# A change to a kernel

A Trainium2 kernel in Tile. Each change is traced through the code before it is run; then its result is given, and at the end why.

## The inputs

From the reference program:

~~~python
D_MODEL = 1024
BATCH = 1
SEQ = 256
DEPTH = 1
HEAD_DIM = 64
HEADS_PER_GROUP = 8
ATTN_GROUPS = ((128, 1), (512, 4), (2048, 16))
N_GROUPS = len(ATTN_GROUPS)
N_ATTN_HEADS = N_GROUPS * HEADS_PER_GROUP
ATTN_WIDTH = HEADS_PER_GROUP * HEAD_DIM
QKV_WIDTH = N_GROUPS * 3 * ATTN_WIDTH
BLOCK = 128
POOL_WINDOWS = (2, 4, 8, 16)
POOL_GROUPS = len(POOL_WINDOWS)
POOL_WIDTH = D_MODEL // 2
PGW = POOL_WIDTH // POOL_GROUPS
NUM_BUCKETS = 32
MAX_DISTANCE = 2048
EPS = 1e-6
SPLIT_SIZES = (QKV_WIDTH, ATTN_WIDTH, POOL_WIDTH, POOL_WIDTH, D_MODEL, D_MODEL)
SPLIT_POINTS = (QKV_WIDTH,
                QKV_WIDTH + ATTN_WIDTH,
                QKV_WIDTH + ATTN_WIDTH + POOL_WIDTH,
                QKV_WIDTH + ATTN_WIDTH + 2 * POOL_WIDTH,
                QKV_WIDTH + ATTN_WIDTH + 2 * POOL_WIDTH + D_MODEL)
IN_WIDTH = QKV_WIDTH + ATTN_WIDTH + 2 * POOL_WIDTH + 2 * D_MODEL
DEPTH_2 = 2
GRID_W = 64
CTX_LEN = 256
MIX_HALF = D_MODEL // 2
RET_HEADS = 4
def setup_inputs(seed=0):
    out = dict(first_inputs(seed))
    for name, value in second_inputs(seed + 1).items():
        if name != "x":
            out[name + "_2"] = value
    return out
def setup_inputs(seed=0):
    import zlib
    import numpy as np
    out = dict(_drawn_inputs(seed))
    spreads = {}
    factors = {'norm_g': 3.026,
     'b_ada': 8.0,
     'ev_gla_gk_b_2': 8.0,
     'ev_gla_norm_g_2': 28.425,
     'od_sink_2': 35.451}
    for name, (base, spread) in spreads.items():
        noise = np.random.default_rng([zlib.crc32(name.encode()), seed]).standard_normal(out[name].shape)
        drawn = base * np.exp(spread * noise) if base else spread * noise
        out[name] = __import__('jax').numpy.asarray(drawn.astype(out[name].dtype))
    for name, factor in factors.items():
        out[name] = (out[name] * factor).astype(out[name].dtype)
    return out
~~~

## The kernel

This version passes the check below. Parts that the changes do not touch are left out, as marked.

~~~python
import math
from contextlib import ExitStack, nullcontext
import numpy as np
import concourse.bass as bass
import concourse.tile as tile
from concourse import mybir
from concourse.masks import make_identity
F32 = mybir.dt.float32
F32R = mybir.dt.float32r
U32 = mybir.dt.uint32
AF = mybir.ActivationFunctionType
ALU = mybir.AluOpType
AX = mybir.AxisListType
PSUM = bass.MemoryType.PSUM
DRAM = bass.MemoryType.DRAM
P = 128
D = 1024
S = 256
KC = D // P
NEG = -1.0e30
EPS = 1e-6
def _consts():
# ... lines 23 to 48 left out
    same = (i[:, None] // 64) == (i[None, :] // 64)
# ... lines 50 to 53 left out
    half = 32
# ... lines 55 to 69 left out
    def __init__(self, *tiles):
        self.tiles = tiles
    def __getitem__(self, ix):
        p, k, *rest = ix
        i = (k.start if isinstance(k, slice) else k) // 4
        k = slice(k.start - 4 * i, k.stop - 4 * i) if isinstance(k, slice) else k - 4 * i
        return self.tiles[i][(p, k, *rest)]
def bcast_rows(ap, n=P):
    return bass.AP(tensor=ap.tensor, offset=ap.offset, ap=[[0, n]] + [list(x) for x in ap.ap][-1:])
def body(tc, a, cst, out):
    nc = tc.nc
    with ExitStack() as ctx:
        const = ctx.enter_context(tc.tile_pool(name="const", bufs=1))
        wpool = ctx.enter_context(tc.tile_pool(name="wpool", bufs=5))
        small = ctx.enter_context(tc.tile_pool(name="small", bufs=6))
        dram = ctx.enter_context(tc.tile_pool(name="dram", bufs=1, space=DRAM))
        psum = ctx.enter_context(tc.tile_pool(name="psum", bufs=8, space=PSUM))
        def bank(tag):
            return psum.tile([P, 512], F32, tag=tag, name=tag, bufs={"mm": 3, "S": 2, "T": 2, "O": 1}[tag])
        def split(hi, lo, src):
            nc.scalar.copy(hi, src)
            queued["split"] = nc.vector.tensor_sub(lo, src, hi.bitcast(F32)).ins
        fillers = []
        def fill(n):
            for _ in range(n):
                if fillers and next(fillers[0], "end") == "end":
                    fillers.pop(0)
        rate = [0]
        queued = {}
        def fill_behind():
            if rate[0] and queued:
                with tc.issue_after(queued["load"]), tc.issue_after(queued["lo"]):
                    fill(rate[0])
        def wload(src, k, n):
            raw = wpool.tile([P, 1024], F32, tag="raw", name="raw", bufs=4)
            queued["load"] = nc.sync.dma_start(raw.rearrange("p (k n) -> p k n", k=k), src).ins
            hi = wpool.tile([P, 1024], F32R, tag="whi", name="whi")
            lo = wpool.tile([P, 1024], F32R, tag="wlo", name="wlo")
            nc.scalar.copy(hi, raw)
            queued["lo"] = nc.vector.tensor_sub(lo, raw, hi.bitcast(F32)).ins
            return hi.rearrange("p (k n) -> p k n", k=k), lo.rearrange("p (k n) -> p k n", k=k)
        def w_a(w, col, nk=KC):
            ts = []
            for k0 in range(0, nk, 4):
                hi, lo = wload(w[k0 * P:(k0 + 4) * P, col:col + 256].rearrange("(k p) n -> p k n", p=P), 4, 256)
                ts += [(hi[:, k], lo[:, k]) for k in range(4)]
            fill_behind()
            return ts
        def w_b(w, col, nk=KC):
            ts = []
            for k0 in range(0, nk, 2):
                hi, lo = wload(w[k0 * P:(k0 + 2) * P, col:col + 512].rearrange("(k p) n -> p k n", p=P), 2, 512)
                ts += [(hi[:, k], lo[:, k]) for k in range(2)]
            fill_behind()
            return ts
        def mm3(o, lhs, rhs, first, last):
            (lh, ll), (rh, rl) = lhs, rhs
            nc.tensor.matmul(o, lh, rh, start=first, stop=False)
            nc.tensor.matmul(o, lh, rl, start=False, stop=False)
            queued["mm"] = nc.tensor.matmul(o, ll, rh, start=False, stop=last).ins
        def col_part(o, ws, j, xs_):
            for k, (wh, wl) in enumerate(ws):
                mm3(o, (wh[:, j * P:(j + 1) * P], wl[:, j * P:(j + 1) * P]), xs_[k], k == 0, k == len(ws) - 1)
        def gemm_a(w, col, xs_):
            ws = w_a(w, col, len(xs_))
            o = bank("mm").rearrange("p (j n) -> p j n", j=2)
            for j in range(2):
                col_part(o[:, j, :], ws, j, xs_)
            return o
        def gemm_b(ws, xh, xl, t):
            n = ws[0][0].shape[-1]
            o = bank("mm")[:, :n]
            for k, w in enumerate(ws):
                mm3(o, (xh[:, k, t * P:(t + 1) * P], xl[:, k, t * P:(t + 1) * P]), w, k == 0, k == len(ws) - 1)
            return o
        def ks(hi, lo, n, t0=0, t1=None):
            return [(hi[:, k, t0:t1], lo[:, k, t0:t1]) for k in range(n)]
        def halves(hi, lo):
            return ks(hi, lo, KC), ks(hi, lo, KC, 0, S), ks(hi, lo, KC, S, 512)
        ident = const.tile([P, P], F32, tag="ident", name="ident")
        neghalf = const.tile([P, 8], F32, tag="neghalf", name="neghalf")
        def transpose(o, i, n=P):
            return nc.tensor.transpose(o, i, ident[:n, :n])
        def rsqrt(v, n):
            y = small.tile([P, n], F32, tag="rs_y", name="rs_y")
            queued["rs"] = nc.gpsimd.tensor_tensor(y, v, neghalf[:, :n], op=ALU.pow).ins
            return y
        cv = const.tile([P, 3, KC], F32, tag="cv", name="cv")
# ... lines 158 to 160 left out
        cst_a = const.tile([P, KC, 32], F32, tag="cst_a", name="cst_a")
        cst_m = const.tile([P, KC, 32], F32, tag="cst_m", name="cst_m")
# ... lines 163 to 165 left out
        sel = const.tile([P, 2, 32], F32, tag="sel", name="sel")
# ... lines 167 to 171 left out
        xs = const.tile([P, 2, D], F32, tag="xs", name="xs")
        for t in range(2):
            nc.sync.dma_start(xs[:, t, :], a["x"][0, t * P:(t + 1) * P, :])
        main = ctx.enter_context(tc.tile_pool(name="main", bufs=1))
        slot = lambda tag, name, shape, dt=F32: main.tile(shape, dt, tag=tag, name=name)
        tmp = lambda shape, name: main.tile(shape, F32, tag="t2", name=name, bufs=4)
        b1 = ctx.enter_context(ExitStack())
        p1t = b1.enter_context(tc.tile_pool(name="p1t", bufs=2))
        def quad(pool, rpool, key, w, col, b, stat, vecs, n=512, rows=""):
            bias = pool.tile([P, n], F32, tag="mvb", name="mvb", bufs=1)
# ... lines 182 to 187 left out
            def product():
                k, raws_ = todo.pop(0)
                for j in range(4):
                    raw = raws_[j * n // 1024]
                    nc.tensor.matmul(acc[32 * j:32 * j + 32, :n], stat[:, k, :], raw[:, j * n % 1024:j * n % 1024 + n], start=k == 0, stop=k == KC - 1)
            for k in range(KC):
                raws_ = []
                for h in range(n // 256):
                    raw = pool.tile([P, 1024], F32, tag="mvraw", name="mvraw", bufs=4)
# ... lines 197 to 205 left out
            r = rpool.tile([P, n], F32, tag="R" + key, name="R" + key, bufs=1) if rpool else tmp([P, n], "R" + key)
            nc.vector.tensor_add(r, acc[:, :n], bias)
            R[key] = r
            if rows:
                rd = dram.tile([vecs, 4 * n], F32, tag="rd" + rows, name="rd" + rows)
# ... lines 211 to 214 left out
        def summed(pool, res, key, w, col, b, stat, vecs, rows=False, name="", accs=None):
            n = D // 4
            r = pool.tile([P, n], F32, tag="mvb", name="mvb", bufs=1)
# ... lines 218 to 220 left out
            if not isinstance(accs, list):
                accs = [pool.tile([P, D], F32, tag=accs or "mva", name="mva", bufs=2) for _ in range(vecs)]
            wv = w.rearrange("(p k) n -> p k n", k=KC)
            for k in range(KC):
                raw = pool.tile([P, D], F32, tag="mvraw", name="mvraw", bufs=4 if pool is p1t else 3)
# ... lines 226 to 237 left out
            if rows:
                rd = dram.tile([vecs, D], F32, tag="rd" + key, name="rd" + key)
# ... lines 240 to 245 left out
        def to_cols(r, name, tag="T"):
            pt = bank(tag)
            n = r.shape[-1] // P
            for c in range(n):
                transpose(pt[:, c * P:(c + 1) * P], r[:, c * P:(c + 1) * P])
            cols = const.tile([P, 4, n, 2], F32, tag=name, name=name)
            nc.vector.tensor_copy(cols, pt[:, :n * P].rearrange("p (c j r) -> p j c r", j=4, r=32)[:, :, :, 0:2])
            return cols.rearrange("p j c m -> p (j c) m")
        def to_rows(g, key, vec, at):
            nc.gpsimd.dma_start(g, bcast_rows(RD[key][vec, at:at + D]))
        def mod_cols(name, lng, lnb, sc, sh, vec):
            A = const.tile([P, KC], F32, tag=name + "A", name=name + "A")
            if lng is None:
                nc.vector.tensor_scalar_add(A, sc[:, :, vec], 1.0)
            else:
                nc.vector.scalar_tensor_tensor(A, sc[:, :, vec], 1.0, gcol[:, :, lng], op0=ALU.add, op1=ALU.mult)
            if lnb is None:
                return A, sh[:, :, vec]
            B = const.tile([P, KC], F32, tag=name + "B", name=name + "B")
            nc.vector.scalar_tensor_tensor(B, sc[:, :, vec], 1.0, gcol[:, :, lnb], op0=ALU.add, op1=ALU.mult)
            nc.vector.tensor_add(B, B, sh[:, :, vec])
            return A, B
        def modulate(z, cols, dst, t0):
            A, B = cols
            for c in range(0, KC, 4):
                pt = bank("T")
                hf = tmp([P, 4, P], "hf")
                for i in range(4):
                    transpose(pt[:, i * P:(i + 1) * P], z[:, (c + i) * P:(c + i + 1) * P])
                for i in range(4):
                    queued["hf"] = nc.scalar.activation(hf[:, i, :], pt[:, i * P:(i + 1) * P], AF.Identity, scale=A[:, c + i:c + i + 1],
                                                        bias=B[:, c + i:c + i + 1]).ins
                hi, lo = (t[:, c:c + 4, t0:t0 + P] for t in dst)
                nc.vector.tensor_copy(hi, hf)
                queued["mod"] = nc.vector.tensor_sub(lo, hf, hi.bitcast(F32)).ins
        def rms_rows(x, pool):
            sq = pool.tile([P, D], F32, tag="sq", name="sq")
            ss = small.tile([P, 1], F32, tag="ss", name="ss")
            nc.scalar.activation(sq, x, AF.Square, accum_out=ss)
            v = small.tile([P, 1], F32, tag="v", name="v")
            nc.vector.tensor_scalar(v, ss, 1.0 / D, EPS, op0=ALU.mult, op1=ALU.add)
            return rsqrt(v, 1)
        def ln_stats(r, half, st=None):
            st = st or small.tile([P, 2, 6], F32, tag="st", name="st")
            nc.vector.bn_stats(st[:, half, :], r[:, 512 * half:512 * half + 512])
            return st
        def ln_scale(st):
            mv = small.tile([P, 2], F32, tag="mvst", name="mvst")
            nc.vector.bn_aggr(mv, st.rearrange("p a b -> p (a b)"))
            v = small.tile([P, 1], F32, tag="v", name="v")
            nc.vector.tensor_scalar_add(v, mv[:, 1:2], 1e-5)
            return mv[:, 0:1], rsqrt(v, 1)
        def ln_norm(r, st):
            mu, rs = ln_scale(st)
            nc.vector.tensor_scalar(r, r, mu, rs, op0=ALU.subtract, op1=ALU.mult)
        R, RD = {}, {}
# ... lines 302 to 308 left out
        gcol = const.tile([P, KC, 11], F32, tag="gcol", name="gcol")
        def gains(srcs, at):
            rows = p1t.tile([32, D], F32, tag="sq", name="rows")
            nc.gpsimd.memset(rows, 0.0)
            n = 0
            for src in srcs:
                (nc.gpsimd if at else nc.scalar).dma_start(rows[n:n + src.shape[0], 0:src.shape[1]], src)
                n += src.shape[0]
            pr = bank("mm")
            for c in range(KC):
                transpose(pr[:, c * 32:(c + 1) * 32], rows[:, c * P:(c + 1) * P], 32)
            nc.vector.tensor_copy(gcol[:, :, at:at + n], pr[:, 0:256].rearrange("p (c r) -> p c r", r=32)[:, :, 0:n])
        gains([a["norm_g"]], 0)
        xT = [bank(t) for t in "TTSS"]
        for t in range(2):
            nc.vector.tensor_scalar_mul(xn[:, t, :], xs[:, t, :], rms_rows(xs[:, t, :], p1t))
            for c in range(KC):
                queued["xT"] = transpose(xT[c // 2][:, S * (c % 2) + P * t:S * (c % 2) + P * t + P], xn[:, t, c * P:(c + 1) * P]).ins
        rs0 = queued["rs"]
        xTs = [p1t.tile([P, 512], F32, tag=t, name="xT") for t in ("B", "B", "pr", "pr")]
        for p in range(4):
            nc.scalar.copy(xTs[p], xT[p])
        rawt = lambda tag: [p1t.tile([P, D], F32, tag=tag, name=tag, bufs={"PT": 2, "mvraw": 4}[tag]) for _ in range(2)]
        raws = [h1a[:, i] for i in range(4)] + [qba[:, i] for i in range(3)] + [A0a[:, 3], h0a[:, 0], h0a[:, 1], h0r[:, 0], h0r[:, 1]] + rawt("PT") + rawt("mvraw")
        wa, ba = a["w_ada"][0], a["b_ada"][0]
        wav = wa.rearrange("(p k) n -> p k n", k=KC)
        bias1 = p1t.tile([P, 512], F32, tag="mvb", name="mvb1", bufs=1)
# ... lines 336 to 338 left out
        def shift_scale(p, half):
# ... lines 340 to 344 left out
            for rs, kk, c0, n in todo:
                for raw, at in zip(rs, (c0, D + c0)):
                    with tc.issue_after(queued["load"]) if "load" in queued else nullcontext():
                        nc.sync.dma_start(raw.rearrange("p (k n) -> p k n", n=n), wav[:, kk, at:at + n])
                with tc.issue_after(queued["xT"]):
                    for k in range(kk.start, kk.stop):
                        for j in range(4):
# ... lines 352 to 356 left out
        A1 = const.tile([P, KC], F32, tag="A1", name="A1")
        w_in = a["w_in"][0]
        first = [bank(t) for t in ("mm", "mm", "mm", "T", "S", "S")]
        def features(p, half=None):
            cols = to_cols(shift_scale(p, half), "c_ada", "O")
            j0, j1 = (0, 2) if half is None else (half, half + 1)
            cs = slice(2 * p + j0, 2 * p + j1)
            nc.vector.scalar_tensor_tensor(A1[:, cs], cols[:, 2 + j0:2 + j1, 0], 1.0, gcol[:, cs, 0], op0=ALU.add, op1=ALU.mult)
            hf = tmp([P, 2, S], "hf")
            for i in range(j0, j1):
                queued["hf"] = nc.scalar.activation(hf[:, i, :], xTs[p][:, S * i:S * i + S], AF.Identity, scale=A1[:, 2 * p + i:2 * p + i + 1],
                                                    bias=cols[:, i, 0:1]).ins
            nc.vector.tensor_copy(hT[:, cs, :], hf[:, j0:j1])
            queued["mod"] = nc.vector.tensor_sub(hL[:, cs, :], hf[:, j0:j1], hT[:, cs, :].bitcast(F32)).ins
        def weights(p, us):
            with tc.issue_after(queued["hf"]), tc.issue_after(queued["mod"]):
                return [wload(w_in[256 * p:256 * p + 256, 512 * u:512 * u + 512].rearrange("(k p) n -> p k n", p=P), 2, 512) for u in us]
        def products(p, ws, k):
# ... lines 375 to 398 left out
        xk = ks(hT, hL, KC)
        with tc.issue_after(rs0):
            gains([a["final_g"].rearrange("(o n) -> o n", o=1), a["ln_g_2"].rearrange("a b n -> (a b) n"), a["ln_b_2"].rearrange("a b n -> (a b) n"), a["pool_scale"]], 1)
        nc.vector.tensor_scalar_mul(gcol[:, :, 10], gcol[:, :, 10], 0.5)
        sg = const.tile([P, 2, KC], F32, tag="sg", name="sg")
# ... lines 404 to 407 left out
        th = const.tile([P, 8], F32, tag="th", name="th")
        nc.gpsimd.dma_start(th, bcast_rows(a["ev_ret_theta_2"].rearrange("o d h -> o (d h)")))
        e_ = const.tile([P, 8], F32, tag="e_", name="e_")
        nc.scalar.activation(e_, th, AF.Exp)
        w_ = const.tile([P, 8], F32, tag="w_", name="w_")
# ... lines 413 to 415 left out
        w2 = const.tile([P, 8], F32, tag="w2", name="w2")
        nc.vector.tensor_mul(w2, w_, w_)
        ser = const.tile([P, 8], F32, tag="ser", name="ser")
# ... lines 419 to 424 left out
        ln_ = const.tile([P, 8], F32, tag="ln_", name="ln_")
        nc.scalar.activation(ln_, e_, AF.Ln, scale=-1.0, bias=1.0)
        big = const.tile([P, 8], F32, tag="big", name="big")
# ... lines 428 to 431 left out
        tabd = dram.tile([24, 384], F32, tag="tabd", name="tabd")
# ... lines 433 to 442 left out
        def quadcols(key, col, n=512, rows=""):
            yield from quad(p1t, None, key, w_mod[0], col, b_mod[0], cst_m, 2, n, rows)
            m0[key] = to_cols(R[key], "m0" + key)
# ... lines 446 to 450 left out
        for g in range(3):
# ... lines 452 to 459 left out
            for i in range(2):
                o = gemm_a(w_in, 1536 * g + 512 + 256 * i, xk) if g else first[2 + i].rearrange("p (j n) -> p j n", j=2)
                nc.scalar.copy(k_[:, 2 * i:2 * i + 2, :], o)
            ws = w_b(w_in, 1536 * g + 1024) if g else None
            for t in range(2):
                nc.scalar.copy(vall[:, g, t, :], gemm_b(ws, hT, hL, t) if g else first[4 + t])
            qT.append(q_)
            kT.append(k_)
        def tanh1(o):
            e = tmp([P] + list(o.shape[1:]), "th")
            nc.scalar.activation(e, o, AF.Tanh, scale=0.5)
            return e
        def silu2(dst, o):
            nc.vector.scalar_tensor_tensor(dst, tanh1(o), 1.0, o, op0=ALU.add, op1=ALU.mult)
        for i in range(2):
            silu2(za[:, 2 * i:2 * i + 2, :], gemm_a(w_in, 4608 + 256 * i, xk))
        for i in range(2):
            nc.scalar.copy(u[:, 2 * i:2 * i + 2, :], gemm_a(w_in, 5120 + 256 * i, xk))
        nc.gpsimd.dma_start(pw, a["pool_w"][0].rearrange("g c e -> c g e"))
        nc.gpsimd.dma_start(icnt, cst["icnt"])
        prev = u
        for s in range(4):
            w_ = 1 << s
            cur = wsum if s == 3 else p1t.tile([P, 4, S], F32, tag="sq", name="wtmp")
# ... lines 484 to 498 left out
        def attention(h2):
            Bs = []
            for e in range(2):
                B = spare[:, 768 * e:768 * e + 768].rearrange("p (g k) -> p g k", g=3) if h2 % 2 else p1t.tile([P, 3, 256], F32, tag="B", name="B", bufs=2)
                nc.gpsimd.dma_start(B, bass.AP(tensor=tabd.tensor, offset=tabd.offset + 384 * (2 * h2 + e), ap=[[1, P], [8 * 384, 3], [1, 256]]))
                Bs.append(B)
            PT = [p1t.tile([P, 3, 384], F32, tag="PT", name="PT") for _ in range(2)]
            for qt in range(2):
                nk = P * (qt + 1)
                parts = [(0, 3)] if qt == 0 else [(0, 2), (2, 3)]
                if qt:
                    prs = [p1t.tile([P, 3, 256], F32, tag="pr", name="pr") for _ in range(2)]
                else:
                    prs = [spare[:, 1536:1920], p1t.tile([P, 384], F32, tag="pr0", name="pr0", bufs=1)]
                    prs = [p.rearrange("p (g k) -> p g k", g=3) for p in prs]
                mins = [None, None]
                for g0, g1 in parts:
# ... lines 516 to 520 left out
                    for e in range(2):
                        m = small.tile([P, 1], F32, tag="m", name="m")
# ... lines 523 to 526 left out
                for e in range(2):
                    pv = prs[e][:, :, 0:nk]
                    den = small.tile([P, 1], F32, tag="den", name="den")
# ... lines 530 to 532 left out
                    for kt in range(qt + 1):
# ... lines 534 to 536 left out
                        at = P * (qt + kt)
                        nc.scalar.copy(PT[e][:, :, at:at + P], tp[:, 0:384].rearrange("p (g q) -> p g q", g=3))
            o = bank("mm")
            for g in range(3):
# ... lines 541 to 556 left out
        yp_h = p1t.tile([P, 4, S], F32R, tag="sq", name="yp_h")
        yp_l = p1t.tile([P, 4, S], F32R, tag="sq", name="yp_l")
# ... lines 559 to 590 left out
        for half in range(2):
# ... lines 592 to 608 left out
        p2r = lr.enter_context(tc.tile_pool(name="p2r", bufs=1, reuse_waits="tile"))
        qa = p2r.tile([P, 2, 512], F32, tag="qa", name="qa")
        ka = p2r.tile([P, 2, 512], F32, tag="ka", name="ka")
# ... lines 612 to 618 left out
        for j in range(2):
            nc.scalar.copy(qa[:, j, :], os_[0][j])
            nc.scalar.activation(ka[:, j, :], os_[1][j], AF.Copy, scale=0.125)
        va = yg
        ws = w_b(evw, 512)
        for T in range(4):
            nc.scalar.copy(va[:, T, :], gemm_b(ws, hH, hL, T))
        fg = p2r.tile([P, D], F32, tag="fg", name="fg")
        nc.gpsimd.dma_start(fg, bcast_rows(a["final_g"]))
        with tc.issue_after(queued["mod"]):
            for t in range(2):
                nc.vector.tensor_mul(xs[:, t, :], xs[:, t, :], fg)
        dpn = p2r.tile([P, 2, 384], F32, tag="dpn", name="dpn")
        nc.gpsimd.dma_start(dpn, cst["dpn"])
        tq = p2r.tile([P, 2, S], F32, tag="tq", name="tq")
        nc.gpsimd.dma_start(tq, cst["tq"])
        sdec = p2r.tile([P, 2, 2], F32, tag="sdec", name="sdec")
        nc.gpsimd.dma_start(sdec, cst["sdec"])
        lgc = ser
        lgp = p2r.tile([P, 2, 2], F32, tag="lgp", name="lgp")
# ... lines 639 to 641 left out
        with tc.issue_after(queued["mod"]):
            W = p2r.tile([P, 4, 384], F32, tag="W", name="W")
# ... lines 644 to 647 left out
            decs = p2r.tile([P, 2, 8], F32, tag="decs", name="decs")
# ... lines 649 to 652 left out
        def head_norm(y, o, first):
# ... lines 654 to 656 left out
            ss = small.tile([P, n], F32, tag="ss8", name="ss8")
# ... lines 658 to 665 left out
        qd = p2r.tile([P, 2, 2, S], F32, tag="qd", name="qd")
# ... lines 667 to 670 left out
        s0 = p2r.tile([P, 2, 2, P], F32, tag="s0", name="s0")
        kws = []
        for i in range(2):
# ... lines 674 to 676 left out
            kw = p2r.tile([P, 2, 4, 64], F32, tag="kw", name="kw", bufs=2)
# ... lines 678 to 682 left out
        for d in range(2):
            for c in range(2):
                for i in range(2):
                    for e in range(2):
                        h = 2 * c + e
                        nc.tensor.matmul(s0v[64 * e:64 * e + 64, d, c, :], kws[i][:, d, h, :], va[:, i, P * h:P * h + P],
                                         start=i == 0, stop=i == 1)
        nc.scalar.copy(s0, s0v)
        def retention(st):
            sm_ = [None] * 4
# ... lines 693 to 722 left out
        p2g = lg.enter_context(tc.tile_pool(name="p2g", bufs=1, reuse_waits="tile"))
        lrT = p2g.tile([P, 512], F32, tag="g", name="lrT", bufs=9)
# ... lines 725 to 728 left out
        tri = p2g.tile([P, 4, P], F32, tag="tri", name="tri")
        nc.gpsimd.dma_start(tri, cst["tri"])
        msk = p2g.tile([P, 2, P], F32, tag="msk", name="msk")
        nc.gpsimd.dma_start(msk, cst["msk"])
        gkw = p2g.tile([P, 4, 2, 64], F32, tag="g", name="gkw", bufs=9)
        nc.gpsimd.memset(gkw[96:128], 0.0)
        gkb = p2g.tile([P, 4, 2, 64], F32, tag="g", name="gkb", bufs=9)
# ... lines 736 to 739 left out
        gng = p2g.tile([P, 1], F32, tag="gng", name="gng")
        nc.gpsimd.dma_start(gng, a["ev_gla_norm_g_2"].rearrange("o n -> n o"))
        ST = p2g.tile([P, 8, 512], F32, tag="ST", name="ST")
# ... lines 743 to 745 left out
        for T in range(4):
# ... lines 747 to 759 left out
        for T in range(4):
            nc.scalar.copy(vb[:, T, :], gemm_b(ws, hH, hL, T))
        qkb = slot("qkb", "qkb", [P, 8, 512])
        qb, kb = qkb[:, 0:4], qkb[:, 4:8]
# ... lines 764 to 775 left out
        def gla_tile(T):
# ... lines 777 to 782 left out
            E = p2g.tile([P, 4, P], F32, tag="g", name="gqd", bufs=9)
            Ei = p2g.tile([P, 4, P], F32, tag="g", name="Ei", bufs=9)
            nc.scalar.activation(E, bp, AF.Exp)
            nc.scalar.activation(Ei, bp, AF.Exp, scale=-1.0)
            dec = small.tile([P, 4, 2], F32, tag="dec", name="dec", bufs=4)
# ... lines 788 to 795 left out
            ke = p2g.tile([P, 4, 2, 64], F32, tag="g", name="ke", bufs=9)
# ... lines 797 to 807 left out
            sm = p2g.tile([P, 4, P], F32, tag="g", name="gsm", bufs=9)
            nc.vector.tensor_mul(sm, sps[0], msk[:, 0:1, :].to_broadcast([P, 4, P]))
            nc.vector.copy_predicated(sm, msk[:, 1:2, :].bitcast(U32).to_broadcast([P, 4, P]), sps[1])
            kvs = [bank("T"), bank("T")]
            for h in range(4):
                for r in range(2):
                    rs = slice(64 * r, 64 * r + 64)
                    nc.tensor.matmul(kvs[r][:, P * h:P * h + P], ke[rs, h, :, :].rearrange("p d n -> p (d n)"), vb[rs, T, P * h:P * h + P], start=True, stop=True)
            for r in range(2):
                n = 2 * T + r
                if n < 7:
                    nc.scalar.copy(ST[0:64, n + 1, :], kvs[r][0:64])
                if n in nxt:
                    nc.scalar.copy(ST[64:128, nxt[n], :], kvs[r][64:128])
            qds[T], sms[T], decT[T] = E, sm, dec
        def chain(n, d):
            m = (n + 1 if n < 7 else None) if d == 0 else nxt.get(n)
            if m is None or n == (0, 3)[d]:
                return
            sl = slice(64 * d, 64 * d + 64)
            for h in range(4):
                hs = slice(P * h, P * h + P)
                nc.vector.scalar_tensor_tensor(ST[sl, m, hs], ST[sl, n, hs], decT[n // 2][sl, h, n % 2:n % 2 + 1], ST[sl, m, hs], op0=ALU.mult, op1=ALU.add)
        def gla_out(T):
            o = bank("OS"[T % 2])
            for h in range(4):
                hs = slice(P * h, P * h + P)
                nc.tensor.matmul(o[:, hs], sms[T][:, h, :], vb[:, T, hs], start=h == 0, stop=False, skip_group_check=True)
                for r in range(2):
                    nc.tensor.matmul(o[64 * r:64 * r + 64, hs], qds[T][:, h, 64 * r:64 * r + 64], ST[:, 2 * T + r, hs], start=False, stop=True, skip_group_check=True)
            head_norm(yg[:, T, :].rearrange("p (h n) -> p h n", h=4), o.rearrange("p (h n) -> p h n", h=4), True)
        for st in range(2):
            for T in (2 * st, 2 * st + 1):
                gla_tile(T)
            for n in range(4 * st, 4 * st + 4):
                chain(n, 0)
            for n in range(4 * st + 3, 4 * st - 1, -1):
                chain(n, 1)
            for T in (2 * st, 2 * st + 1):
                gla_out(T)
        for y, col in ((yr, 1024), (yg, 2560)):
            ws = w_b(evw, col)
            for T in range(4):
                o = gemm_b(ws, hH, hL, T)
                e = p2g.tile([P, 512], F32, tag="sg2", name="sg2", bufs=3)
                nc.scalar.activation(e, o, AF.Tanh, scale=0.5)
                nc.vector.scalar_tensor_tensor(e, e, 1.0, o, op0=ALU.add, op1=ALU.mult)
                nc.vector.tensor_mul(y[:, T, :], y[:, T, :], e)
        yH = p2g.tile([P, KC, 512], F32R, tag="ST", name="yH")
        yL = slot("qkb", "yL", [P, KC, 512], F32R)
        for c in range(KC):
            pt = bank("T")
            y = yr if c < 4 else yg
            for T in range(4):
                transpose(pt[:, T * P:(T + 1) * P], y[:, T, (c % 4) * P:(c % 4 + 1) * P])
            if c < 4:
                nc.scalar.copy(yH[:, c, :], pt)
                nc.vector.tensor_sub(yL[:, c, :], pt, yH[:, c, :].bitcast(F32))
            else:
                nc.scalar.activation(yH[:, c, :], pt, AF.Identity, scale=gng)
                nc.vector.scalar_tensor_tensor(yL[:, c, :], pt, gng, yH[:, c, :].bitcast(F32), op0=ALU.mult, op1=ALU.subtract)
        A1t = slot("A1", "A1t", [P, 4, D])
        xc, gx, gc = A1t[:, 0:2], A1t[:, 2], A1t[:, 3]
        for t in range(2):
            nc.sync.dma_start(xc[:, t, :], a["ctx_2"][0, t * P:(t + 1) * P, :])
        to_rows(gc, "b0", 1, 0)
        to_rows(gx, "b0", 0, 0)
        def resid(T):
            return xc[:, T, :] if T < 2 else xs[:, T - 2, :]
        def gate_add(y, o, T, hs):
            tm = tmp([P, 512], "tm")
            nc.vector.tensor_mul(tm, o, (gc, gx)[T // 2][:, hs])
            nc.vector.tensor_add(y[:, T, hs], y[:, T, hs], tm)
        def proj_out(r, w, xh, xl, Ts, after):
            sts = {}
            for half in range(2):
                ws = w_b(w, 512 * half)
                hs = slice(512 * half, 512 * half + 512)
                for i, T in enumerate(Ts):
                    o = gemm_b(ws, xh, xl, i)
                    nc.vector.tensor_mul(r[:, T, hs], o, (gc, gx)[T // 2][:, hs])
                    nc.vector.scalar_tensor_tensor(r[:, T, hs], resid(T)[:, hs], alpha, r[:, T, hs], op0=ALU.mult, op1=ALU.add)
                    sts[T] = ln_stats(r[:, T, :], half, sts.get(T))
                    if half:
                        ln_norm(r[:, T, :], sts[T])
                        if i:
                            after(Ts[i - 1])
        def new_resid(T, z, lnr):
            nc.vector.tensor_mul(resid(T), z, lnr[0])
            nc.vector.tensor_add(resid(T), resid(T), lnr[1])
        def ln_rows(t, idx):
            nc.gpsimd.dma_start(t[0], bcast_rows(a["ln_g_2"][idx]))
            nc.gpsimd.dma_start(t[1], bcast_rows(a["ln_b_2"][idx]))
            return t
        def mlp(layer, Ts, xks, y, pool, mid, late, norm, after):
            n = len(Ts) * P
            w1, w2 = a["mlp_w1_2"][layer], a["mlp_w2_2"][layer]
            for g in range(8):
                if g == 3:
                    rate[0] = 3
                fx = (main, pool)[g % 2].tile([P, 8, n], F32R, tag=("qkb", "fx")[g % 2], name="fx")
                fh, fl = fx[:, 0:4], fx[:, 4:8]
                if layer and g < 1:
                    ws = w_b(w1, 512 * g)
                    for i in range(2):
                        o = gemm_b(ws, *h2, i)
                        f = pool.tile([P, 512], F32, tag="f", name="f", bufs=2)
                        nc.scalar.activation(f, o, AF.Relu)
                        nc.scalar.activation(f, f, AF.Square)
                        pt = bank("T")
                        for c in range(4):
                            transpose(pt[:, c * P:c * P + P], f[:, c * P:c * P + P])
                        tv = pt.rearrange("p (c n) -> p c n", c=4)
                        split(fh[:, :, i * P:i * P + P], fl[:, :, i * P:i * P + P], tv)
                os_ = [bank("mm" if i < 2 else "S")[:, :n] for i in range(4)] if not layer and g == 0 else None
                if not layer and g == 0:
                    ws = [w_a(w1, 256 * i) for i in range(2)]
                    for part, xk_ in xks[0]:
                        for i in range(2):
                            for j in range(2):
                                col_part(os_[2 * i + j][:, part], ws[i], j, xk_)
                            mid()
                for i in range(0 if layer and g < 1 else 2):
                    if g:
                        ws = w_a(w1, 512 * g + 256 * i)
                    for j in range(2):
                        if g:
                            o = bank("mm")[:, :n]
                            col_part(o, ws, j, xks[1])
                        else:
                            o = os_[2 * i + j]
                        f = pool.tile([P, n], F32, tag="f", name="f", bufs=2)
                        nc.scalar.activation(f, o, AF.Relu)
                        nc.scalar.activation(f, f, AF.Square)
                        split(fh[:, 2 * i + j, :], fl[:, 2 * i + j, :], f)
                with tc.issue_after(queued["split"]):
                    late(g)
                if g == 0:
                    rate[0] = 2
                if g < 7:
                    for half in range(2):
                        ws = w_b(w2[512 * g:512 * g + 512, :], 512 * half, 4)
                        hs = slice(512 * half, 512 * half + 512)
                        for i, T in enumerate(Ts):
                            o = gemm_b(ws, fh, fl, i)
                            if g == 0:
                                nc.vector.tensor_copy(y[:, T, hs], o)
                            else:
                                nc.vector.tensor_add(y[:, T, hs], y[:, T, hs], o)
                    continue
                for T in Ts:
                    nc.vector.tensor_mul(y[:, T, :], y[:, T, :], (gc, gx)[T // 2])
                    nc.vector.scalar_tensor_tensor(y[:, T, :], resid(T), alpha, y[:, T, :], op0=ALU.mult, op1=ALU.add)
                ws = [w_b(w2[512 * g:512 * g + 512, :], 512 * half, 4) for half in range(2)]
                sts, ends = {}, []
                def products(T, half):
                    with tc.issue_after(ends[-2]) if len(ends) > 1 else nullcontext():
                        o = gemm_b(ws[half], fh, fl, Ts.index(T))
                    ends.append(queued["mm"])
                    gate_add(y, o, T, slice(512 * half, 512 * half + 512))
                def normed(T):
                    norm(y[:, T, :], ln_stats(y[:, T, :], 1, ln_stats(y[:, T, :], 0)))
                for T in Ts[-2:]:
                    for half in range(2):
                        products(T, half)
                    normed(T)
                if len(Ts) > 2:
                    after(2)
                    for T in Ts[:2]:
                        products(T, 0)
                    after(3)
                    for T in Ts[:2]:
                        products(T, 1)
                    with tc.issue_after(queued["mod"]):
                        normed(0)
                        normed(1)
                    after(0)
        def new_h(name):
            return Cat(*(slot(t, name + t, [P, 4, 512], F32R) for t in ("h0", "h0b"))), slot("h1", name + "l", [P, KC, 512], F32R)
        ctx_first = lambda h: (((slice(0, S), halves(*h)[1]), (slice(S, 512), halves(*h)[2])), halves(*h)[0])
        r0 = slot("A0", "r0", [P, 4, D])
        cc = mod_cols("c0b", 2, 6, m0["sc2"], m0["b"][:, 8:16], 1)
        cx = mod_cols("x0b", 2, 6, m0["sc2"], m0["b"][:, 8:16], 0)
        h1 = new_h("hB")
        mod0 = lambda T: modulate(r0[:, T, :], (cc, cx)[T // 2], h1, P * T)
        proj_out(r0, a["ev_w_out_2"][0], yH, yL, range(4), mod0)
        lg.close()
        lm = ctx.enter_context(ExitStack())
        pm = lm.enter_context(tc.tile_pool(name="pm", bufs=1, reuse_waits="tile"))
        mod1 = {}
        fillers.append(summed(pm, None, "ga2_0", w_mod[0], 5 * D, b_mod[0], cst_m, 2, True))
        for i, key in enumerate(("sh1", "sc1", "ga1", "sh2", "sc2", "ga2")):
            fillers.append(summed(pm, mod1, key, w_mod[1], D * i, b_mod[1], cst_m, 2 if i < 2 else 1, i % 3 == 2))
        lnr = ln_rows([pm.tile([P, D], F32, tag="lnr", name="lnr0", bufs=2) for _ in range(2)], (0, 0))
        todo = [3]
        def mid0():
            if todo:
                mod0(todo.pop())
        def late0(g):
            for T in range(4) if g == 0 else [g - 2] if 1 < g < 6 else []:
                if g:
                    new_resid(T, resid(T), lnr)
                else:
                    nc.scalar.copy(resid(T), r0[:, T, :])
            if g == 4:
                to_rows(gc, "ga2_0", 1, 0)
                to_rows(gx, "ga2_0", 0, 0)
        y0 = slot("A0", "y0", [P, 4, D])
        rate[0] = 0
        def after0(T):
            if "h" not in mod1:
                fill(100)
                mod1["h"] = new_h("hC")
                mod1["cc"] = mod_cols("c0a", 3, 7, mod1["sc1"], mod1["sh1"], 1)
                mod1["cx"] = mod_cols("x0a", 3, 7, mod1["sc1"], mod1["sh1"], 0)
            modulate(y0[:, T, :], (mod1["cc"], mod1["cx"])[T // 2], mod1["h"], P * T)
            if T == 3:
                with tc.issue_after(queued["hf"]):
                    for t in (2, 3):
                        nc.scalar.copy(resid(t), y0[:, t, :])
        mlp(0, [0, 1, 2, 3], ctx_first(h1), y0, pm, mid0, late0, ln_norm, after0)
        lm.close()
        l1 = ctx.enter_context(ExitStack())
        p4 = l1.enter_context(tc.tile_pool(name="p4", bufs=1, reuse_waits="tile"))
        h, hc, hx = halves(*mod1["h"])
        wq = a["od_w_qkv_2"][0]
        rope = p4.tile([P, 2, S], F32, tag="rope", name="rope")
        nc.gpsimd.dma_start(rope, cst["rope"])
        wm = p4.tile([P, 2, 512], F32, tag="wm", name="wm")
        nc.gpsimd.dma_start(wm, cst["wm"])
        sink = p4.tile([P, 2, 16], F32, tag="sink", name="sink")
        nc.gpsimd.dma_start(sink[:, 0], bcast_rows(a["od_sink_2"][0]))
        nc.vector.tensor_scalar_mul(sink[:, 1], sink[:, 0], -1.0)
        swap = [(i + 16) % 32 for i in range(32)]
        def rot(dst, src, n, scale):
            s_ = p4.tile([P, n, S], F32, tag="rots", name="rots", bufs=2)
            nc.scalar.activation(dst, src, AF.Copy, scale=scale)
            nc.vector.stream_shuffle(s_, dst, swap)
            nc.vector.tensor_mul(s_, s_, rope[:, 1:2, :].to_broadcast([P, n, S]))
            nc.vector.tensor_mul(dst, dst, rope[:, 0:1, :].to_broadcast([P, n, S]))
            nc.vector.tensor_add(dst, dst, s_)
        qs_ = xc[:, 0].rearrange("p (b e n) -> p b e n", b=2, n=S)
        Q2 = p4.tile([P, 2, 2, 2, S], F32R, tag="PT", name="Q2")
        aHL = slot("qkb", "aHL", [P, 2 * KC, S], F32R)
        aH, aL = aHL[:, 0:KC], aHL[:, KC:2 * KC]
        sides = [(e, slice(64 * e, 64 * e + 64), slice(64 - 64 * e, 128 - 64 * e)) for e in range(2)]
        def rot_q(kv):
            b = kv % 2
            q = qs_[:, b]
            rot(q, gemm_a(wq, 256 * kv, hx), 2, 0.125)
            r = main.tile([P, 2, S], F32R, tag="t2", name="qr", bufs=4)
            nc.scalar.copy(r, q)
            return r
        def put_q(kv, r):
            b = kv % 2
            q = qs_[:, b]
            for e, nat, oth in sides:
                nc.sync.dma_start(Q2[oth, b, e].bitcast(F32), r[nat].bitcast(F32))
                nc.vector.tensor_sub(Q2[nat, b, e], q[nat], r[nat].bitcast(F32))
        kT = gc.rearrange("p (j n) -> p j n", j=2)
        vN = p4.tile([P, 4, 256], F32, tag="vN", name="vN")
        wk, wv = w_a(wq, 1024), w_a(wq, 1280)
        kb_ = [bank("mm"), bank("mm")]
        KK = slot("A0", "KK", [P, 2, 2, 2, 512], F32R)
        for half, xk_ in ((1, hx), (0, hc)):
            hs = slice(S * half, S * half + S)
            for j in range(2):
                col_part(kb_[j][:, hs], wk, j, xk_)
                if half:
                    rot(kT[:, j:j + 1, hs], kb_[j][:, hs].unsqueeze(1), 1, 1.0)
                else:
                    nc.scalar.copy(kT[:, j, hs], kb_[j][:, hs])
            for T in (2 * half, 2 * half + 1):
                nc.scalar.copy(vN[:, T, :], gemm_b(wv, *mod1["h"], T))
            if half:
                modulate(y0[:, 1, :], mod1["cc"], mod1["h"], P)
                put_q(0, rot_q(0))
            for e, nat, oth in sides:
                nc.scalar.copy(KK[nat, 0, :, e, hs], kT[nat, :, hs])
                nc.vector.tensor_sub(KK[nat, 1, :, e, hs], kT[nat, :, hs], KK[nat, 0, :, e, hs].bitcast(F32))
                nc.sync.dma_start(KK[oth, :, :, e, hs].bitcast(F32), KK[nat, :, :, e, hs].bitcast(F32))
        to_rows(gx, "ga1", 0, 0)
        def window(kv, c, qt):
            qs = slice(P * qt, P * qt + P)
            sp = [bank("S"), bank("S")]
            for e in range(2):
                for part in range(2):
                    queued["qk"] = nc.tensor.matmul(sp[e], Q2[:, kv % 2, e, c % 2, qs], KK[:, part, kv // 2, kv % 2, :], start=part == 0, stop=part == 1).ins
            m = small.tile([P, 2], F32, tag="m2", name="m2")
            den = small.tile([P, 2], F32, tag="den2", name="den2")
            es = small.tile([P, 2], F32, tag="es2", name="es2")
            prs = []
            for e in range(2):
                pr_ = p4.tile([P, 512], F32, tag="pr", name="pr", bufs=4)
                nc.vector.tensor_tensor_reduce(out=pr_, in0=sp[e], in1=wm[:, qt, :], scale=-1.0, scalar=sink[:, 1, 2 * c + e:2 * c + e + 1],
                                               op0=ALU.add, op1=ALU.min, accum_out=m[:, e:e + 1])
                nc.scalar.activation(pr_, pr_, AF.Exp, scale=-1.0, bias=m[:, e:e + 1], accum_out=den[:, e:e + 1])
                nc.scalar.activation(es[:, e:e + 1], m[:, e:e + 1], AF.Exp, bias=sink[:, 0, 2 * c + e:2 * c + e + 1])
                prs.append(pr_)
            nc.vector.tensor_add(den, den, es)
            nc.vector.reciprocal(den, den)
            PT = p4.tile([P, 2, 4, P], F32, tag="pT", name="PT", bufs=2)
            for e in range(2):
                if e:
                    nc.scalar.activation(prs[e], prs[e], AF.Copy, scale=den[:, e:e + 1])
                else:
                    nc.vector.tensor_scalar_mul(prs[e], prs[e], den[:, e:e + 1])
                tp = bank("T")
                for kt in range(4):
                    transpose(tp[:, kt * P:(kt + 1) * P], prs[e][:, kt * P:(kt + 1) * P])
                nc.scalar.copy(PT[:, e], tp.rearrange("p (k q) -> p k q", k=4))
            op = bank("O")
            for kt in range(4):
                for e in range(2):
                    nc.tensor.matmul(op[64 * e:64 * e + 64, 0:P], vN[:, kt, 64 * kv:64 * kv + 64], PT[:, e, kt, :], start=kt == 0, stop=kt == 3)
            split(aH[:, c, qs], aL[:, c, qs], op[:, 0:P])
        lnr = ln_rows([p4.tile([P, D], F32, tag="lnr", name="lnrr", bufs=2) for _ in range(2)], (0, 1))
        put_q(1, rot_q(1))
        for kv in range(4):
            cs = (2 * kv, 2 * kv + 1)
            for n, (c, qt) in enumerate([(c, qt) for c in cs for qt in range(2)] if kv < 3 else [(c, qt) for qt in range(2) for c in cs]):
                window(kv, c, qt)
                if n == 0 and kv < 2:
                    with tc.issue_after(queued["qk"]):
                        r = rot_q(kv + 2)
            if kv < 2:
                put_q(kv + 2, r)
            if kv in (1, 2):
                with tc.issue_after(queued["split"]):
                    new_resid(kv + 1, resid(kv + 1), lnr)
        r1 = slot("A0", "r1", [P, 4, D])
        cx = mod_cols("x0b", 4, 8, mod1["sc2"], mod1["sh2"], 0)
        h2 = new_h("hD")
        mod2 = lambda T: modulate(r1[:, T, :], cx, h2, P * (T - 2))
        proj_out(r1, a["od_w_out_2"][0], aH, aL, (2, 3), mod2)
        l1.close()
        lz = ctx.enter_context(ExitStack())
        pz = lz.enter_context(tc.tile_pool(name="pz", bufs=1, reuse_waits="tile"))
        mod2(3)
        lnr = ln_rows([pz.tile([P, D], F32, tag="lnr", name="lnr2", bufs=2) for _ in range(2)], (1, 0))
        lnr1 = lnr
        def late1(g):
            for T in (2, 3) if g == 0 else [g] if g in (2, 3) else []:
                if g:
                    new_resid(T, resid(T), lnr1)
                else:
                    nc.scalar.copy(resid(T), r1[:, T, :])
        lnr = ln_rows([pz.tile([P, D], F32, tag="lnr3", name="lnr3", bufs=2) for _ in range(2)], (1, 1))
        to_rows(gx, "ga2", 0, 0)
        y1 = slot("A0", "y1", [P, 4, D])
        done = []
        def norm1(y, st):
            mu, rs = ln_scale(st)
            T = len(done)
            for half in range(2):
                hs = slice(512 * half, 512 * half + 512)
                nc.vector.scalar_tensor_tensor(y[:, hs], y[:, hs], mu, lnr[0][:, hs], op0=ALU.subtract, op1=ALU.mult)
                nc.vector.scalar_tensor_tensor(y[:, hs], y[:, hs], rs, lnr[1][:, hs], op0=ALU.mult, op1=ALU.add)
                (nc.sync, nc.scalar)[half].dma_start(out[0, T * P:(T + 1) * P, hs], y[:, hs])
            done.append(T)
        hk = ks(*h2, KC, 0, S)
        mlp(1, [2, 3], (((slice(0, S), hk),), hk), y1, pz, lambda: None, late1, norm1, lambda T: None)
_NAMES = ["x", "c", "norm_g", "w_ada", "b_ada", "w_in", "pool_w", "pool_scale", "w_attn_br", "w_pool_br", "w_out", "rel_bias",
          "final_g", "c_2", "ctx_2", "c_ctx_2", "w_mod_2", "b_mod_2", "ln_g_2", "ln_b_2", "mlp_w1_2", "mlp_w2_2", "ev_w_in_2",
          "ev_ret_theta_2", "ev_gla_gk_w_2", "ev_gla_gk_b_2", "ev_gla_norm_g_2", "ev_w_out_2", "od_w_qkv_2", "od_sink_2", "od_w_out_2"]
def kernel(**inputs):
    import concourse.bacc as bacc
    from concourse.bass_utils import run_bass_kernel_spmd
    nc = bacc.Bacc("TRN2", target_bir_lowering=False, num_devices=1)
    arrays, a, cst = {}, {}, {}
    for name in _NAMES:
        v = np.ascontiguousarray(inputs[name])
        arrays[f"in_{name}_dram"] = v
        a[name] = nc.dram_tensor(f"in_{name}_dram", v.shape, mybir.dt.from_np(v.dtype), kind="ExternalInput").ap()
    for name, v in _consts().items():
        arrays[f"cst_{name}_dram"] = v
        cst[name] = nc.dram_tensor(f"cst_{name}_dram", v.shape, mybir.dt.from_np(v.dtype), kind="ExternalInput").ap()
    out = nc.dram_tensor("out_0_dram", (1, S, D), F32, kind="ExternalOutput").ap()
    with tile.TileContext(nc, schedule_with_timeline_sim=True) as tc:
        body(tc, a, cst, out)
    r = run_bass_kernel_spmd(nc, [arrays], core_ids=[0])
    return r.results[0]["out_0_dram"]
~~~

## The check

Each version is built for the chip and then run in the instruction-level simulator with its race detector on. The run must end, and the outputs must be finite and agree with the reference within bounds. A version can fail by a data race, a semaphore race, a deadlock, NaN or inf, wrong values, a read of memory that it has not written, or a refusal by the build. The simulator fills memory that was never written with NaN and refuses most reads of bytes that still belong to an earlier tile. Tile gives a tile its slot at its first write; tiles of one tag take their slots in the order in which the code first writes them, while other ready work may be reordered; a deadlock over slots is found when the kernel is built.

## Change 1, to the kernel above

~~~diff
--- before.py
+++ after.py
@@ -1008,7 +1008,8 @@
                 if g:
                     new_resid(T, resid(T), lnr)
                 else:
-                    nc.scalar.copy(resid(T), r0[:, T, :])
+                    with tc.issue_after(queued["hf"]):
+                        nc.scalar.copy(resid(T), r0[:, T, :])
             if g == 4:
                 to_rows(gc, "ga2_0", 1, 0)
                 to_rows(gx, "ga2_0", 0, 0)
@@ -1077,11 +1078,12 @@
                     rot(kT[:, j:j + 1, hs], kb_[j][:, hs].unsqueeze(1), 1, 1.0)
                 else:
                     nc.scalar.copy(kT[:, j, hs], kb_[j][:, hs])
+            if half:
+                put_q(0, rot_q(0))
             for T in (2 * half, 2 * half + 1):
                 nc.scalar.copy(vN[:, T, :], gemm_b(wv, *mod1["h"], T))
             if half:
                 modulate(y0[:, 1, :], mod1["cc"], mod1["h"], P)
-                put_q(0, rot_q(0))
             for e, nat, oth in sides:
                 nc.scalar.copy(KK[nat, 0, :, e, hs], kT[nat, :, hs])
                 nc.vector.tensor_sub(KK[nat, 1, :, e, hs], kT[nat, :, hs], KK[nat, 0, :, e, hs].bitcast(F32))
@@ -1151,7 +1153,8 @@
                 if g:
                     new_resid(T, resid(T), lnr1)
                 else:
-                    nc.scalar.copy(resid(T), r1[:, T, :])
+                    with tc.issue_after(queued["hf"]):
+                        nc.scalar.copy(resid(T), r1[:, T, :])
         lnr = ln_rows([pz.tile([P, D], F32, tag="lnr3", name="lnr3", bufs=2) for _ in range(2)], (1, 1))
         to_rows(gx, "ga2", 0, 0)
         y1 = slot("A0", "y1", [P, 4, D])
~~~

### Trace

1. Hunks, in the diff's order.
 - `late0`, g == 0: the four ScalarE copies `resid(T) <- r0[:, T, :]` gain an ordering edge to `queued["hf"]`. Buffers: r0 (tag A0), xc, xs.
 - K/V section, half == 1: `put_q(0, rot_q(0))` moves ahead of the vN products of T = 2, 3 and ahead of `modulate(y0[:, 1, :], ...)`. Touched: tags whi, wlo, raw, PSUM tag mm, tag t2 (`qr`, `hf`), rots, Q2, qs_.
 - `late1`, g == 0: the same edge on the copies from r1.

2. Hunk 1. Which instruction is `queued["hf"]` there? `mid0` ran inside `mlp` before `late(0)`, and its first call did `mod0(3)`. The value is thus the last ScalarE activation of that modulate. It reads r0 through transposes and writes an hf tile; it uses nothing that the copies produce. The surrounding `issue_after(queued["split"])` names a VectorE instruction, so it puts no edge on ScalarE copies. The new edge points back to earlier ScalarE work. It adds order and takes away none of the data dependencies.

3. Hunk 2, data first. Does the moved `rot_q(0)` read anything not yet written? It reads `hx`, columns 256:512 of `mod1["h"]`, written by `after(2)` and `after(3)`. `modulate(y0[:, 1, :], ..., P)` writes columns 128:256 only. `rope` is loaded, and `Q2` and `qs_` are written by this path itself. No unwritten read arises here.

4. Hunk 2, weight slots. `wpool` has `bufs=5`, which holds for whi and for wlo. `w_a` with nk = 8 makes two `wload` calls, k0 = 0 and 4.
 - `wk`: slots 1, 2. `wv`: slots 3, 4.
 - `gemm_a(wq, 0, hx)`: first load takes slot 5; the second is a sixth tile and needs a release.
 What can release one? `wk` tiles are read again in half = 0 by `col_part(kb_[j][:, hs], wk, j, hc)`, and `hc` is columns 0:256. `wv` tiles are read again by `gemm_b(wv, ..., T)` for T = 0 and 1; each wv tile is still needed by T = 1. Every one of the four held tiles therefore has a reader of columns 128:256.

5. Who writes columns 128:256? In `mlp(0, ...)` the calls are `after(2)`, `after(3)`, `after(0)`; `after(1)` is never called. T = 1 is written solely by `modulate(y0[:, 1, :], mod1["cc"], mod1["h"], P)`. So the sixth weight tile waits for this modulate.

6. Did the old order escape? There the modulate stood before `rot_q`. Its hf tiles came first in tag t2, so the columns could be written. Then the half = 0 `wk` products, which target banks already held by `kb_`, could be scheduled as other ready work while the second wq load waited. They free slots 1 and 2, and the load proceeds. The count of six against five is consistent with a passing build.

7. In the new order, does the modulate still get to run? It calls `tmp([P, 4, P], "hf")`, which is `main.tile(..., tag="t2", bufs=4)`. `rot_q` allocates `main.tile([P, 2, S], F32R, tag="t2", name="qr", bufs=4)`, first written by `nc.scalar.copy(r, q)`. Tiles of one tag are first written in code order, so both hf tiles of the modulate now come behind `qr`, however many of the four slots are free. The write of `qr` needs `rot`, which reads the complete output of `gemm_a`, k = 0..7. Products k = 4..7 need the sixth weight tile.
 The chain closes on itself: sixth whi tile -> release of a wk or wv tile -> h columns 128:256 -> modulate(1) -> its hf tile -> `qr` written -> `gemm_a` complete -> sixth whi tile. No member can go first.

8. PSUM mm, three banks, gives a second block. `kb_` holds two, and `gemm_a` takes the third with its k = 0 product and keeps it until the rot activation reads it. The vN banks of T = 2, 3 come behind it, and so do those of T = 0, 1, so no wv tile is released either.

9. Hunk 3. `mod2(3)` is traced before `mlp(1, ...)`, so `queued["hf"]` is its last ScalarE activation. Copies from r1 behind it produce nothing that it waits for. Harmless here, for that reason.

10. Weighing. Hunks 1 and 3 only add backward order. Hunk 2 makes a slot cycle that rests on fixed counts (five slots, six tiles) and on the tag order of t2, not on timing, so it should appear on every schedule, when the build assigns slots. The omitted bodies (`attention`, `gla_tile` and others) play no part in it. The forecast is a deadlock found while building.

Verdict before the run: it deadlocks (chance of passing: 4 in 100).

### Result

The version deadlocked.

~~~text
DeadlockException: Deadlock detected!
Tile whi_8638 (needed by I-8640, InstTensorCopy from kernel.py::108) is waiting for a slot of tag 'whi' (without tag= or offset=, a tile's tag is its name) of pool 'wpool' (bufs=5); all of that tag's slots are held by whi_8545, whi_8551, whi_8557, whi_8563, whi_8632.
Tile mm_8703 (needed by I-8704, InstMatmult from kernel.py::127) is waiting for a slot of tag 'mm' (without tag= or offset=, a tile's tag is its name) of pool 'psum' (bufs=3); all of that tag's slots are held by mm_8567, mm_8568, mm_8642.
Tile raw_9022 (needed by I-9023, InstDMACopy from kernel.py::105) is waiting for a slot of tag 'raw' (without tag= or offset=, a tile's tag is its name) of pool 'wpool' (bufs=4); all of that tag's slots are held by raw_8636, raw_8898, raw_8904, raw_9016.
If the tiles on a line above must be live at the same time, raise bufs= for their tag or give some of them another tag.
  line 1189, in kernel: with tile.TileContext(nc, schedule_with_timeline_sim=True) as tc:
~~~

## Trying a fix

Step 7 found this cycle, on the counts of steps 4 and 5: whi_8638 is the sixth tile, whi_8545 to whi_8563 are wk and wv, and mm_8642 is the open `gemm_a` bank beside `kb_`. The T = 1 modulate must precede `qr` in tag t2; `rot_q(0)` can still precede the vN products.

~~~diff
--- before.py
+++ after.py
@@ -1080,9 +1080,8 @@
                     nc.scalar.copy(kT[:, j, hs], kb_[j][:, hs])
             if half:
+                modulate(y0[:, 1, :], mod1["cc"], mod1["h"], P)
                 put_q(0, rot_q(0))
             for T in (2 * half, 2 * half + 1):
                 nc.scalar.copy(vN[:, T, :], gemm_b(wv, *mod1["h"], T))
-            if half:
-                modulate(y0[:, 1, :], mod1["cc"], mod1["h"], P)
             for e, nat, oth in sides:
                 nc.scalar.copy(KK[nat, 0, :, e, hs], kT[nat, :, hs])
~~~

Both hf tiles now come before `qr`, so columns 128:256 are written without `gemm_a`. The half = 0 products of wk then run in the two `kb_` banks and free two whi and two wlo slots for the second wq load. The new risk is that all vN banks queue behind the third mm bank, but no wk product needs them, and `gemm_a` frees that bank. A fault hidden later remains possible, though unlikely. Chance of passing: 90 in 100.

The patched version passed the check.

The run confirms that placing the T = 1 modulate before `put_q(0, rot_q(0))` is enough, with all vN products still behind it; the patched version was not run on a chip. It does not print the t2 order or the schedule. The patch cures the fault for the check. It gives up one part of the change, the place of `rot_q(0)` ahead of the modulate. No other printed place needs mending.

## Why change 1 failed

The rule that decides the case is the stated one that tiles of one tag are first written in code order: a free t2 slot does not let `hf` pass `qr`. The message does not print t2, so that link is read from the code.

Before the change, `hf` preceded `qr`. The sixth weight tile then had to wait only for the half = 0 products of wk, which write banks already held by `kb_` and need nothing from the open gemm.

On a chip. The build stops while the instructions are being ordered, so no program exists and nothing reaches a chip.

The trace in hindsight. The forecast was right. Step 7 decided it, resting on steps 4 and 5. The message confirms the full whi tag and, as step 8 said, a full mm tag with the next bank waiting. Step 6's escape fits the pass of the patched version, where the modulate again precedes `rot_q(0)`; that run prints no schedule. It also shows that the vN products of T = 2 and 3 need not come before `rot_q(0)`. The patched version keeps the `queued["hf"]` edges in `late0` and `late1`, so steps 2 and 9 fit its pass.

To carry over. When a block that loads weights moves ahead of a call producing data that readers of the held weight tiles need, count the tag's live tiles against `bufs`. Then check whether the first-write order of any shared tag puts that producer behind the moved block.
